# A change to a kernel

A Trainium2 kernel in raw Bass. Each change is traced through the code before it is run; then its result is given, and at the end why.

## The inputs

From the reference program:

~~~python
D_MODEL = 1024
BATCH = 1
SEQ = 512
DEPTH = 1
D_MIX = D_MODEL
D_REC = D_MIX // 2
D_ATT = D_MIX - D_REC
N_LRU_BLOCKS = 8
LRU_BLOCK = D_REC // N_LRU_BLOCKS
LRU_C = 8.0
CONV_WIDTH = 4
HEAD_DIM = 64
N_HEADS = D_ATT // HEAD_DIM
DILATED_PATTERNS = ((128, 1), (512, 4), (2048, 16))
ROPE_THETA = 10000.0
NORM_EPS = 1e-6
NEG_INF = -1e30
D_IN_PROJ = 2 * D_REC + 4 * D_ATT
SPLIT_IDX = (D_REC, 2 * D_REC, 2 * D_REC + D_ATT, 2 * D_REC + 2 * D_ATT, 2 * D_REC + 3 * D_ATT)
GRID_W = 64
CTX_LEN = 256
N_BRANCH = 3
BRANCH_WIDTH = D_MODEL // 2
POOL_WINDOWS = (2, 4, 8, 16)
POOL_GROUPS = len(POOL_WINDOWS)
POOL_GROUP_DIM = BRANCH_WIDTH // POOL_GROUPS
DIFF_HEAD_DIM = 64
DIFF_HEADS = BRANCH_WIDTH // (2 * DIFF_HEAD_DIM)
DIFF_V_DIM = 2 * DIFF_HEAD_DIM
DIFF_QK_WIDTH = DIFF_HEADS * 2 * DIFF_HEAD_DIM
DIFF_V_WIDTH = DIFF_HEADS * DIFF_V_DIM
ROPE_AXIS_FREQS = DIFF_HEAD_DIM // 4
Q_BLOCK = 128
RWKV_HEAD = 64
RWKV_HEADS = BRANCH_WIDTH // RWKV_HEAD
DECAY_LORA = 64
def setup_inputs(seed=0):
    out = dict(first_inputs(seed))
    for name, value in second_inputs(seed + 1).items():
        if name != "x":
            out[name + "_2"] = value
    return out
def setup_inputs(seed=0):
    import zlib
    import numpy as np
    out = dict(_drawn_inputs(seed))
    spreads = {}
    factors = {'conv_b': 3.531,
     'b_rg_a': 8.0,
     'b_rg_x': 8.0,
     'norm1_g_2': 4.24,
     'norm2_g_2': 3.234,
     'pool_scale_2': 3.405,
     'q_norm_g_2': 8.0,
     'k_norm_g_2': 8.0,
     'lambda_qk_2': 4.548,
     'subln_g_2': 27.596,
     'decay_w2_2': 6.55,
     'aaa_a0_2': 2.711,
     'aaa_a2_2': 3.628,
     'k_k_2': 22.417,
     'k_a_2': 3.399,
     'gn_w_2': 43.028,
     'gn_b_2': 64.0}
    for name, (base, spread) in spreads.items():
        noise = np.random.default_rng([zlib.crc32(name.encode()), seed]).standard_normal(out[name].shape)
        drawn = base * np.exp(spread * noise) if base else spread * noise
        out[name] = jnp.asarray(drawn.astype(out[name].dtype))
    for name, factor in factors.items():
        out[name] = (out[name] * factor).astype(out[name].dtype)
    return out
~~~

## The kernel

This version passes the check below. Parts that the changes do not touch are left out, as marked.

~~~python
import math
from contextlib import ExitStack
import numpy as np
import concourse.bass as bass
from concourse import mybir
F = mybir.dt.float32
I32 = mybir.dt.int32
U32 = mybir.dt.uint32
ALU = mybir.AluOpType
ACT = mybir.ActivationFunctionType
AX = mybir.AxisListType.X
D = 1024
S = 512
CTX = 256
NP = 16
NO = 8
# ... lines 17 to 61 left out
    def up(self, *name):
        self.n += 16
        self.at[name] = self.n
        return self.sem, 16
    def __getitem__(self, name):
        return self.sem, self.at.get(name if isinstance(name, tuple) else (name,), 0)
class Line:
# ... lines 69 to 73 left out
    def wait_ge(self, *tokens):
        for sem, value in tokens:
            if value > self.seen.get(id(sem), 0):
                self.seen[id(sem)] = value
                self.e.wait_ge(sem, value)
    def then_inc(self, *name):
        if not self.chain:
            self.ins.then_inc(self.sem, 1)
            self.n += 1
        assert self.dry or self.at[name] == self.n, name
        assert not self.dry or name not in self.at, name
        self.at[name] = self.n
        return self
    def mark(self, *name):
        self.at[name] = self.n
    def last(self):
        return self.sem, self.n
# ... lines 91 to 102 left out
    def dma(self, out, in_, signal):
        self.e.dma_start(out, in_).then_inc(*signal)
# ... lines 105 to 108 left out
    def tt(self, out, a, b, op):
        self.begins()
        return self.ends(self.e.tensor_tensor(out, a, b, op))
# ... lines 112 to 116 left out
    def stt(self, out, a, s, b, op0, op1):
        self.begins()
        return self.ends(self.e.scalar_tensor_tensor(out=out, in0=a, scalar=s, in1=b, op0=op0, op1=op1))
# ... lines 120 to 146 left out
    def act(self, out, a, func, **kw):
        self.begins()
        return self.ends(self.e.activation(out, a, func, **kw))
# ... lines 150 to 174 left out
    def free(self, token, *name):
        self.freed[name] = (token,)
# ... lines 177 to 189 left out
    def __init__(self, tile, n, top=0):
        self.t, self.n, self.top = tile, n, top
    def get(self, w, dt=None, **dims):
        a = self.t[:, self.top:self.top + w]
        self.top += w
        assert self.top <= self.n, (self.top, self.n)
        if dt is not None:
            a = a.bitcast(dt)
        if dims:
            names = " ".join(dims)
            a = a.rearrange(f"p ({names}) -> p {names}", **dims)
        return a
# ... lines 202 to 216 left out
class Stream:
    def __init__(self, bufs, counts, order):
        self.bufs, self.counts = bufs, counts
        self.slot = {c: n % len(bufs) for n, c in enumerate(order)}
        self.before = {c: order[n - len(bufs)] for n, c in enumerate(order) if n >= len(bufs)}
    def buf(self, c):
        return self.bufs[self.slot[c]]
    def count(self, c):
        return self.counts[self.slot[c]]
    def landed(self, c):
        return self.count(c)["w", c]
MAIN_CHUNKS = [0, 1, 2, 3, 6, 7, 8, 9, 10, 11, 4, 5, *range(14, 24), 12, 13, 24, 25, *range(26, 34), *range(40, 45)]
# ... lines 229 to 239 left out
def build(nc, T_):
# ... lines 241 to 243 left out
    mods2 = internal("mods2", (2, 6144))
    xd = internal("xd", (128, 4096))
# ... lines 246 to 248 left out
    fd = internal("fd", (2 * S, D))
    yd = internal("yd", (2 * S, D))
    ydv = yd.rearrange("(j t p) d -> j t p d", j=2, p=128)
    out_d = T_["out"].rearrange("o (t p) d -> p (o t) d", p=128)
    x_in = T_["x"].rearrange("o (t p) d -> p (o t) d", p=128)
    ctx_in = T_["ctx_2"].rearrange("o (t p) d -> p (o t) d", p=128)
    fdv = fd.rearrange("(j t p) d -> j p t d", j=2, p=128)
    ctx = ExitStack()
    with ctx:
# ... lines 258 to 261 left out
        T, V, A, G, Y = Line(sem("s_pe"), False), Line(sem("s_dve"), True), Line(sem("s_act"), True), \
            Line(sem("s_pool"), True), Line(sem("s_sp"), False)
        ps = Psum(PSUM)
        counts = []
        def dma(name):
            counts.append(Count(sem("d_" + name)))
            return counts[-1]
        d_par, d_cst, d_x, d_bias, d_lnc, d_pos, d_wbd, d_na = [
            dma(n) for n in ("par", "cst", "x", "bias", "lnc", "pos", "wbd", "na")]
# ... lines 271 to 278 stand in the diff
        d_b4 = [dma("b40"), dma("b41")]
        d_gs, d_gl = dma("gs"), [dma(f"gl{i}") for i in range(8)]
        d_y12, d_out = [dma(f"y12_{i}") for i in range(4)], dma("out")
        ar = Arena(A_, NCOL)
        wbufs = [ar.get(4096) for _ in range(3)]
        W = Stream(wbufs, [dma(f"w{i}") for i in range(3)], MAIN_CHUNKS)
# ... lines 285 to 289 left out
        mark0 = ar.top
        X, HT = ar.get(4096, t=4, d=1024), ar.get(4096, k=8, s=512)
        base = ar.top
        r0 = ar.get(4096)
        sg = r0[:, 0:24]
# ... lines 295 to 298 left out
        ht1 = [r0[:, 1024 * i:1024 * (i + 1)] for i in range(4)]
        XA, XC = ar.get(2064, m=4, s=516), ar.get(2048, m=4, s=512)
        dead = Arena(A_, 0, ar.top)
# ... lines 302 to 306 left out
        dead.n = ar.top
# ... lines 308 to 311 left out
        sl = [r0[:, 512 * i:512 * (i + 1)] for i in range(8)]
# ... lines 313 to 317 left out
        HCT = r0[:, 0:2048].rearrange("p (k s) -> p k s", k=8)
        ar.top = base + 2048
# ... lines 320 to 336 left out
        ar.top = mark2
# ... lines 338 to 341 left out
        mk_top = ar.top
# ... lines 343 to 348 left out
        ar.top = mark4
# ... lines 350 to 386 left out
        c4 = lambda n: slice(128 * n, 128 * n + 128)
# ... lines 388 to 390 left out
        assert b01_top >= mark4
        ar.top = b01_top
        B01, MG = ar.get(4096, b=2, m=4, s=512), ar.get(4096, m=8, s=512)
        gt = [HT[:, i, :] for i in range(8)]
        early = W.buf(42)[:, 0:2048].rearrange("p (m s) -> p m s", m=4)
        br = [early, B01[:, 1], B2]
        ar.top = mark2 + 10240
# ... lines 398 to 403 left out
        EF, DF, Gg, PT, R12, P12, Q12, H64, COL = [ar.get(8, t=4, e=2) for _ in range(9)]
# ... lines 405 to 407 left out
        OVi, OVx, cnt, ov, o1, onesr = [ar.get(32) for _ in range(6)]
        EID, EB = ar.get(16), ar.get(32)
        SUM = ar.get(160, t=5, e=32)
# ... lines 411 to 430 stand in the diff
        SGm, AC = [ar.get(512) for _ in range(2)], [ar.get(512) for _ in range(2)]
        ACT_T = [ar.get(512, k=4, s=128) for _ in range(2)]
# ... lines 433 to 443 stand in the diff
        wk = lambda c: W.buf(c).rearrange("p (k n) -> p k n", k=8)
        wq = lambda c: W.buf(c).rearrange("p (k n) -> p k n", k=4)
        q4 = lambda b: b.rearrange("p (q s) -> p q s", q=4)
        def load(c):
            if c in W.before:
                Y.wait_ge(T["w", W.before[c]])
            Y.dma(W.buf(c), T_["w"][c], W.count(c).up("w", c))
# ... lines 451 to 454 left out
        def modulation_row(j):
            T.wait_ge(V["cs"], W.landed(j), *ps.take(ALL8, "mr", j))
# ... lines 457 to 465 left out
        def turn8(name, n, h, ring):
            for half in range(2):
                T.wait_ge(*ps.take(ring, name, n, half))
                b = ps[name, n, half]
                for q in range(4):
                    T.tr(b[:, c4(q)], h[:, c4(4 * half + q)], ident)
                T.then_inc(name, n, half)
        def turn8_act(name, n, dst, i):
            A.wait_ge(T[name, n, 0])
            A.act(dst[:, 0:4, c4(i)], q4(ps[name, n, 0]), ACT.Copy).then_inc(name, n, 0)
# ... lines 476 to 480 left out
        def pre_sync():
            Y.dma(par, T_["params"], d_par.up("par"))
            Y.dma(cst, T_["consts"], d_cst.up("cst"))
            Y.dma(bias[0:18, :], T_["bias"], d_bias.up("bias"))
# ... lines 485 to 501 left out
        def pre_scalar():
            def row(j):
# ... lines 504 to 506 left out
                A.act(mrow[j % 3], ps["mr", j], ACT.Copy).then_inc("mr", j)
# ... lines 508 to 527 left out
        def pre_vector():
# ... lines 529 to 543 left out
            for i in range(4):
                V.ts(ht1[i], X[:, i, :], small1[:, 24 + i:25 + i], None, ALU.mult).then_inc("n1", i)
# ... lines 546 to 549 left out
            for j in (2, 3):
                columns(j)
                o = mods[:, 4 * j:4 * j + 4]
                V.stt(o, o, 1.0, P["npre"][:, 4 * j - 8:4 * j - 4], ALU.add, ALU.mult).then_inc("gmod", j)
# ... lines 554 to 563 left out
        def proj1_tensor():
# ... lines 565 to 570 left out
            for c, m in PROJ1:
                T.wait_ge(W.landed(c), *ps.take(ALL8, "p1", c, m))
# ... lines 573 to 583 left out
        def proj1_scalar():
# ... lines 585 to 587 left out
            for c, m in PROJ1:
# ... lines 589 to 592 left out
                if c == 6:
                    A.act(XA[:, m, 4:516], b, ACT.Copy).then_inc("xa", m)
# ... lines 595 to 597 left out
                elif c == 10:
                    A.act(VN[:, m, :], b, ACT.Copy).then_inc("v1", m)
# ... lines 600 to 648 left out
        def ada_tensor(j, q, ring):
            c, M = ada_chunk(j), ada_m(j)
            if q < 2:
                if q == 0:
                    T.wait_ge(W.landed(c), *ps.take(ring, "ada", j))
# ... lines 654 to 662 left out
        def ada_scalar(j, q):
            if q == 1:
# ... lines 665 to 669 left out
                A.act(mrow[j % 3], ps["ada", j], ACT.Copy).then_inc("adp", j)
                ps.free(A.last(), "ada", j)
            if q == 2:
                A.wait_ge(T["ads", j])
                A.act(mrow[j % 3][0:ada_m(j), :], ps["ads", j][0:ada_m(j), :], ACT.Copy).then_inc("ada", j)
# ... lines 675 to 701 left out
        def lru_scalar(x):
# ... lines 703 to 717 left out
            if x in (29, 30):
                A.wait_ge(V["ya", 3])
                for m in (2 * x - 58, 2 * x - 57):
                    if m > 1:
                        A.wait_ge(T["rs", m - 2])
                    A.act(tm[m % 2], XC[:, m, :], ACT.Square).then_inc("rsq", m)
# ... lines 724 to 744 left out
        def lru_vector(x):
# ... lines 746 to 760 left out
            if x % 7 == 5 and 0 <= m < 4:
                V.stt(tm[3], tm[3], 2.0, tm[4], ALU.mult, ALU.mult).then_inc("ms", m)
# ... lines 763 to 815 left out
        def att_scalar():
# ... lines 817 to 819 left out
            for x in range(len(IT1) + 3):
                if x < len(IT1):
# ... lines 822 to 827 left out
                    A.act(Pb[x % 3][:, 0:n], Sb[x % 3][:, 0:n], ACT.Exp, bias=st1[:, 56 + x % 3:57 + x % 3],
                          accum_out=st1[:, a:a + 1]).then_inc("p1", x)
                if 0 <= x - 2 < len(IT1):
# ... lines 831 to 834 left out
                    A.act(PTb[(x - 2) % 2][:, 0:n], ps["pt1", x - 2][:, 0:n], ACT.Copy).then_inc("pt1", x - 2)
# ... lines 836 to 845 left out
        def att_vector():
# ... lines 847 to 851 left out
            for x in range(len(IT1) + 3):
# ... lines 853 to 864 left out
                if 0 <= x - 3 < len(IT1) and IT1[x - 3][1] == 7:
# ... lines 866 to 878 left out
                    V.stt(y, y, st1[:, 48 + i:49 + i], nbb, ALU.mult, ALU.mult).then_inc("yb", i)
# ... lines 880 to 901 left out
        def out1_tensor():
            T.wait_ge(V["yan"])
            for i in range(4):
                for hf in range(2):
                    T.wait_ge(W.landed(12 + hf), V["ybt", i], *ps.take(ALL8, "mix", i, hf))
# ... lines 907 to 923 left out
        def out1_scalar():
# ... lines 925 to 928 left out
            for i in range(4):
# ... lines 930 to 934 left out
                A.act(msb[i % 2][:, 0:512], ps["mix", i, 0], ACT.Copy).then_inc("mix", i)
# ... lines 936 to 948 left out
        def out1_vector():
# ... lines 950 to 959 left out
            for i in range(4):
# ... lines 961 to 969 left out
                V.tt(X[:, i, :], X[:, i, :], mx, ALU.add).then_inc("x1", i)
# ... lines 971 to 991 left out
        def proj2_gpsimd():
# ... lines 993 to 998 left out
            G.wait_ge(V["b0", 3])
            G.dma(brd[0], B0.rearrange("p m s -> p (m s)"), d_br.up("b0"))
        def proj2_tensor():
# ... lines 1002 to 1016 left out
            for n, m in TILES2:
                c = CHUNK2[n]
                T.wait_ge(W.landed(c), *ps.take(ALL8, "p2", n, m))
# ... lines 1020 to 1031 left out
        def proj2_scalar():
            def normed(n, m):
# ... lines 1034 to 1039 left out
                A.act(sq_of[n](m), ps["p2", n, m][:, 0:w], ACT.Square).then_inc("sq", n, m)
                yield
                A.wait_ge(T["bs", n, m])
                A.act(sq_of[n](m), ps["bs", n, m][:, 0:w], ACT.Sqrt, bias=eps[:, 0:1], scale=1.0 / 64).then_inc("rt", n, m)
# ... lines 1044 to 1046 left out
            for n, m in TILES2:
                if n == "pool":
                    A.wait_ge(T["p2", n, m], V["pz"])
                    A.act(PP[:, m, 8:520], ps["p2", n, m], ACT.Copy).then_inc("pool", m)
# ... lines 1051 to 1055 left out
                elif n == "v":
                    A.wait_ge(T["p2", n, m])
                    A.act(VD[:, m, :], ps["p2", n, m], ACT.Copy).then_inc("v2", m)
# ... lines 1059 to 1064 left out
        def proj2_vector():
            def pooled(m):
# ... lines 1067 to 1082 left out
                V.ts(B0[:, m, :], ps["pw", m], P["pscale"][:, m:m + 1], None, ALU.mult).then_inc("b0", m)
                ps.free(V.last(), "pw", m)
            def normed(n, m):
                w, raw, sq = wide(n), raw_of[n](m), sq_of[n](m)
                yield
                V.wait_ge(A["rt", n, m])
                V.rec(sq, sq)
                V.stt(raw, ps["p2", n, m][:, 0:w], P["qn" if n == "q" else "kn"], sq, ALU.mult, ALU.mult).then_inc("nrm", n, m)
# ... lines 1091 to 1121 left out
        def diff_gpsimd():
            G.wait_ge(V["b1", 3])
# ... lines 1124 to 1156 left out
        def diff_scalar():
            A.wait_ge(T["end2"], V["end2"], d_br["b0"])
            for x in range(NX + 3):
                if x < NX:
                    o = 4 * (x % 2)
                    for mp in range(2):
# ... lines 1163 to 1165 left out
                        A.act(Pm[x % 3][mp], ps["s2", x, mp][:, 0:768], ACT.Exp, bias=st2[:, o + mp:o + mp + 1],
                              scale=0.125, accum_out=st2[:, 8 + o + mp:9 + o + mp]).then_inc("e2", x, mp)
                        ps.free(A.last(), "s2", x, mp)
                if 0 <= x - 2 < NX:
# ... lines 1170 to 1172 left out
                    A.act(AT[(x - 2) % 2], ps["pt2", x - 2][:, 0:768], ACT.Copy).then_inc("pt2", x - 2)
# ... lines 1174 to 1188 left out
        def diff_vector():
            def out(i):
                V.wait_ge(T["tb", i])
                V.cp(B1[:, :, c4(i)], q4(ps["tb", i])).then_inc("b1", i)
                ps.free(V.last(), "tb", i)
            for x in range(NX + 3):
# ... lines 1195 to 1203 left out
                if 0 <= x - 1 < NX:
                    o, p = 4 * ((x - 1) % 2), Pm[(x - 1) % 3]
                    rc = st2[:, 16 + o:18 + o]
# ... lines 1207 to 1210 left out
                    V.stt(p[0], p[0], rc[:, 0:1], p[1], ALU.mult, ALU.subtract).then_inc("mix2", x - 1)
                if x % 4 == 0 and x >= 8:
                    out((x - 8) // 4)
                if 0 <= x - 3 < NX and IT2[x - 3][1] == 3:
# ... lines 1215 to 1220 left out
                    V.stt(y, y, LAM1, SUB, ALU.mult, ALU.mult).then_inc("yd", i)
# ... lines 1222 to 1243 left out
        def proj3_tensor():
# ... lines 1245 to 1259 left out
            for c, m, fi in TILES3:
                T.wait_ge(W.landed(c))
# ... lines 1262 to 1280 left out
        def proj3_scalar():
# ... lines 1282 to 1290 left out
            def keys(m):
                A.wait_ge(V["kk0", m])
                A.act(kt[m % 2], KK[:, m, :], ACT.Square).then_inc("kq", m)
# ... lines 1294 to 1301 left out
            for c, m, fi in TILES3:
# ... lines 1303 to 1310 left out
                A.act(PR[fi % 2][:, 258:770], ps["p3", fi], ACT.Copy).then_inc("p3", fi)
# ... lines 1312 to 1413 left out
        def gate_scalar(j):
# ... lines 1415 to 1418 left out
            A.act(GO, ps["gt", n, m], ACT.Copy).then_inc("gt", n, m)
            ps.free(A.last(), "gt", n, m)
        half = lambda a, lv: a.rearrange("p h (b two m) -> p h b two m", two=2, m=1 << lv)
# ... lines 1422 to 1451 left out
        def finish_scalar(c, st, wait):
# ... lines 1453 to 1458 left out
            A.act(B2[:, :, c4(c - 2)], q4(ps["ft", c]), ACT.Copy).then_inc("b2", c)
# ... lines 1460 to 1489 left out
        def rec_tensor(step, d, n, h_, fin):
# ... lines 1491 to 1531 left out
            elif step[0] == "u":
                lv = int(step[1])
                T.wait_ge(V["xb", d, n, lv], *ps.take(ring, "lu", d, n, lv))
# ... lines 1535 to 1605 left out
        def rec_scalar(step, d, n, h_, fin):
# ... lines 1607 to 1618 left out
            elif step == "p2":
# ... lines 1620 to 1630 left out
                A.act(B.DD[n % 3].rearrange("p m c -> p (m c)").unsqueeze(2), B.Lr[:, :, 64 * (1 - d):64 * (1 - d) + 1],
                      ACT.Copy).then_inc("e", d, n)
            elif step == "kn":
                for j in range(2):
# ... lines 1635 to 1639 left out
                    A.act(B.KNB[n % 2][:, j, :], ps["kn", d, n, j], ACT.Copy).then_inc("kn", d, n, j)
# ... lines 1641 to 1654 left out
            elif step == "y":
                if lat(d, n) and not second(n):
                    A.wait_ge(T["y", d, n])
                    A.act(YS[:, c - 2, :], ps["y", d, n], ACT.Copy).then_inc("y", c)
# ... lines 1659 to 1689 left out
        def rec_vector(step, d, n, h_, fin):
# ... lines 1691 to 1749 left out
            elif step[0] == "x":
# ... lines 1751 to 1760 left out
                V.then_inc("xb", d, n, lv)
# ... lines 1762 to 1815 left out
        def merge_gpsimd():
            G.wait_ge(T["lu", 0, 5, 5], V["tu", 0, 5])
            G.dma(early.rearrange("p m s -> p (m s)"), brd[0], d_re0.up("b0"))
            for c in (40, 41):
                if c == 41:
                    G.wait_ge(*rend(0), *rend(1))
                G.wait_ge(T["w", W.before[c]])
                G.dma(W.buf(c), T_["w"][c], d_b4[c - 40].up("w"))
            G.dma(X.rearrange("p t d -> p (t d)"), xd, d_xb.up("x"))
            G.wait_ge(T["br0"], V["br0"], A["br0"])
# ... lines 1826 to 1831 left out
        def merge_tensor(last):
            for n, m in GJ:
                cb = 40 + n
                T.wait_ge(d_b4[n]["w"] if n < 2 else W.landed(cb), *ps.take(BRBANK, "br", n, m))
                if m == 0:
                    T.wait_ge(*([d_re0["b0"]], [d_re1["b1"]], [A["b2", c] for c in (2, 3, 4, 5)])[n])
# ... lines 1838 to 1844 left out
                if (n, m) == (1, 7):
                    T.mark("br0")
        def merge_scalar(last):
            A.wait_ge(*rend(0), *rend(1))
            for j, (n, m) in enumerate(GJ):
# ... lines 1850 to 1853 left out
                if (n, m) == (1, 7):
                    A.mark("br0")
        def merge_vector(last):
            V.wait_ge(*rend(0), *rend(1))
            for j, (n, m) in enumerate(GJ):
                if (n, m) == (2, 0):
                    V.mark("br0")
                    V.wait_ge(T["br0"], A["br0"])
# ... lines 1862 to 1865 left out
                    V.wait_ge(d_rt["tok"])
# ... lines 1867 to 1869 left out
                    V.stt(gs2, gs2, 1.0, n2, ALU.add, ALU.mult)
# ... lines 1871 to 1876 left out
                    V.tt(gg, gg, ps["br", n, m], ALU.mult)
                    ps.free(V.last(), "br", n, m)
                    V.tt(MG[:, m, :], MG[:, m, :], gg, ALU.add)
# ... lines 1880 to 1886 stand in the diff
        def route_tensor():
            def out(i, hf):
                T.wait_ge(W.landed(43 + hf), *ps.take(SIX, "ow", i, hf))
                for k in range(8):
                    T.mm(ps["ow", i, hf], MG[:, k, c4(i)], wk(43 + hf)[:, k, :], k == 0, k == 7)
                T.then_inc("ow", i, hf)
                if i == 3:
                    T.mark("w", 43 + hf)
            def logits(i):
                T.wait_ge(A["f4", i, 0], V["f4", i, 1], d_rt["wr"], *ps.take(SIX, "rt", i))
                for k in range(8):
                    T.mm(ps["rt", i][:, 0:36], HT[:, k, c4(i)], WRT[:, k, :], k == 0, k == 7)
                T.then_inc("rt", i)
# ... lines 1900 to 1903 left out
            def slots(i):
                for j in range(2):
                    T.wait_ge(V["slot", i, j])
                    T.mm(ps["slots"][:, 0:NP], at_row(i, j), in_pair(i, j), (i, j) == (0, 0), (i, j) == (3, 1))
            T.wait_ge(V["mg", 2, 7], *ps.take(SLOT, "slots"))
            for i in range(5):
# ... lines 1910 to 1913 left out
                if i:
                    T.wait_ge(V["h3", i - 1])
                    turn8("f4", i - 1, ht3[i - 1], SIX)
# ... lines 1917 to 1928 left out
        def over_slots_tensor(p):
            if p == 12:
                T.wait_ge(*ps.take(ALL8, "slots2"))
                for i in range(4):
                    for j in range(2):
                        T.wait_ge(V["slot2", i, j])
                        T.mm(ps["slots2"][:, 0:NO], at_row(i, j), in_over(i, j), (i, j) == (0, 0), (i, j) == (3, 1))
                T.then_inc("slots2")
        def route_scalar():
            ss = small
            for i in range(5):
                if i:
# ... lines 1941 to 1947 stand in the diff
            A.wait_ge(V["dif"])
            A.act(exd, dif, ACT.Exp).then_inc("exd")
# ... lines 1950 to 1962 stand in the diff
                xs = X[:, i, hf * 512:(hf + 1) * 512]
                V.wait_ge(T["ow", i, hf])
                V.tt(tt_[hf], ps["ow", i, hf], rowA[:, hf * 512:(hf + 1) * 512], ALU.mult)
                ps.free(V.last(), "ow", i, hf)
                V.wait_ge(d_xb["x"])
                V.tt(xs, xs, tt_[hf], ALU.add)
            def group(i):
                V.wait_ge(T["rt", i])
                V.cp(GP[:, i, 0:4], ps["rt", i][:, 0:4])
# ... lines 1972 to 1975 left out
                V.pred(LE[:, i, :], EQ[:, i, :].bitcast(U32), ps["rt", i][:, 4:36])
                ps.free(V.last(), "rt", i)
            def expert(i):
# ... lines 1979 to 1985 left out
                V.ts(H64[:, i, :], EF[:, i, :], NP - 0.5, 64.0, ALU.is_ge, ALU.mult)
                V.stt(COL[:, i, :], H64[:, i, :], -NP / 64.0, EF[:, i, :], ALU.mult, ALU.add)
                for j in range(2):
                    V.ts(in_pair(i, j), C["iota32"][:, 0:NP], COL[:, i, j:j + 1], TOKF[:, j, i:i + 1], ALU.is_equal, ALU.mult)
            def place(i):
# ... lines 1991 to 1997 left out
                for j in range(2):
                    V.ts(at_row(i, j), C["iota128"], P12[:, i, j:j + 1], None, ALU.is_equal).then_inc("slot", i, j)
                V.cp(RK[:, i, :], b)
                ps.free(V.last(), "rank", i)
            for i in range(5):
# ... lines 2003 to 2008 left out
                if i < 4:
                    out(i, 1)
                    V.then_inc("x2", i)
                if i:
                    group(i - 1)
                if i < 4:
                    V.wait_ge(A["ss", i])
                    V.rec(ss[:, 16 + i:17 + i], ss[:, 8 + i:9 + i])
                    V.stt(ht3[i], X[:, i, :], ss[:, 16 + i:17 + i], gs2, ALU.mult, ALU.mult)
                    V.tt(ht3[i], ht3[i], sh2, ALU.add).then_inc("h3", i)
# ... lines 2019 to 2022 left out
            V.ts(IDX[:, 0:NP], ps["slots"][:, 0:NP], float(NOBODY), None, ALU.add).then_inc("idx")
# ... lines 2024 to 2036 left out
            V.cp(Gg[:, :, 1], g2_).then_inc("gate")
# ... lines 2038 to 2041 left out
        def over_slots_vector():
# ... lines 2043 to 2060 left out
            V.stt(RK, Q_, -64.0, RK, ALU.mult, ALU.add)
            yield
            V.ts(EB, C["iota32"], NP - 0.5, 64.0 * NB - NP, ALU.is_ge, ALU.mult)
            V.tt(EB, EB, C["iota32"], ALU.add)
            V.tt(DM, Q_, bm(OVx, 4), ALU.add)
            V.ts(IN, DM, NO + 0.5, 64.0 * NB - NO, ALU.is_ge, ALU.mult)
            V.tt(DM, DM, IN, ALU.add)
            V.stt(DM, DM, NP - 1.0, bm(EB, 4), ALU.add, ALU.subtract)
# ... lines 2069 to 2071 left out
            V.stt(DM, RK, float(NB), DM, ALU.mult, ALU.add)
# ... lines 2073 to 2079 left out
            V.stt(DF, PT, -float(NB), DF, ALU.mult, ALU.add)
            for i in range(4):
                for j in range(2):
                    V.ts(at_row(i, j), C["iota128"], PT[:, i, j:j + 1], None, ALU.is_equal)
                    V.ts(in_over(i, j), C["iota32"][:, NP:NB], DF[:, i, j:j + 1], TOKF[:, j, i:i + 1], ALU.is_equal, ALU.mult)
# ... lines 2085 to 2088 left out
            V.wait_ge(T["slots2"])
            V.ts(IDX[:, NP:NB], ps["slots2"][:, 0:NO], float(NOBODY), None, ALU.add)
            V.mark("idx2")
            ps.free(V.last(), "slots2")
        end5 = lambda: (T["end5"], V["end5"], A["end5"], d_fd[1, 3])
        def experts_gpsimd():
            G.wait_ge(V["idx"], d_fd[1, 3], G["xg"])
            for p in range(NP + 3):
                if p < NP:
                    if p > 1:
# ... lines 2099 to 2116 stand in the diff
                T.wait_ge(*ps.take(ALL8, "tn", p, half_))
                for q in range(4):
                    T.tr(ps["tn", p, half_][:, c4(q)], XG[p % 2][:, c4(4 * half_ + q)], ident)
                T.then_inc("tn", p, half_)
        def expert_enter_tensor(T, V, ps, p, j, W_):
            w = [W_.buf((p, 2 * j + s)).rearrange("p (k n) -> p k n", k=8) for s in range(2)]
            T.wait_ge(W_.landed((p, 2 * j)), W_.landed((p, 2 * j + 1)), V["xt", p, 1], *ps.take(ALL8, "en", p, j))
            for k in range(8):
                for s in range(2):
                    r = slice(64 * s, 64 * s + 64)
                    T.mm(ps["en", p, j][r, :], XT[p % 2][:, k, r], w[s][:, k, :], k == 0, k == 7)
            T.then_inc("en", p, j)
            for q in (2 * j, 2 * j + 1):
                T.mark("we", (p, q))
        def expert_back_tensor(T, V, ps, p):
            T.wait_ge(V["ac", p], *ps.take(ALL8, "eb", p))
            for q in range(4):
                T.tr(ps["eb", p][:, c4(q)], AC[p % 2][:, c4(q)], ident)
# ... lines 2135 to 2142 stand in the diff
                        r = slice(64 * s, 64 * s + 64)
                        T.mm(ps["dn", p, hf][r, :], ACT_T[p % 2][:, k, r], w[s][:, k, hf * 512:(hf + 1) * 512], k == 0, k == 3)
                T.then_inc("dn", p, hf)
            for q in (4, 5):
                T.mark("we", (p, q))
        def experts_tensor(T, V, A, ps, W_, xg, n, over_slots=lambda p: None):
            expert_turn_tensor(T, ps, 0, xg[0]["xg", 0])
            for p in range(n + 1):
                if p < n:
                    expert_enter_tensor(T, V, ps, p, 0, W_)
                if p >= 1:
                    expert_back_tensor(T, V, ps, p - 1)
                if p < n:
                    expert_enter_tensor(T, V, ps, p, 1, W_)
                if p + 1 < n:
                    expert_turn_tensor(T, ps, p + 1, xg[(p + 1) % 2]["xg", p + 1])
# ... lines 2159 to 2165 stand in the diff
                    if p > 1:
                        V.wait_ge(T["en", p - 2, 1])
                    V.cp(XT[p % 2][:, 4 * half_:4 * half_ + 4, :], q4(ps["tn", p, half_])).then_inc("xt", p, half_)
                    ps.free(V.last(), "tn", p, half_)
            turn(0)
            for p in range(n + 1):
                if p < n:
                    V.wait_ge(A["sg", p])
                    V.tt(SGm[p % 2], SGm[p % 2], ps["en", p, 0], ALU.mult)
                    ps.free(V.last(), "en", p, 0)
                    V.wait_ge(T["en", p, 1])
                    if p > 1:
                        V.wait_ge(T["eb", p - 2])
                    V.tt(AC[p % 2], SGm[p % 2], ps["en", p, 1], ALU.mult).then_inc("ac", p)
                    ps.free(V.last(), "en", p, 1)
# ... lines 2181 to 2188 stand in the diff
                    if p > 1:
                        A.wait_ge(V["ac", p - 2])
                    A.act(SGm[p % 2], ps["en", p, 0], ACT.Sigmoid).then_inc("sg", p)
                if p >= 1:
                    A.wait_ge(T["eb", p - 1])
                    if p > 2:
# ... lines 2195 to 2207 stand in the diff
        def over_load(r, p, q):
            if (p, q) in WO.before:
                Y.wait_ge(oT["we", WO.before[p, q]])
            src = T_["w"][0] if Y.dry else T_["w"][bass.ds(r * 3 + (45 + q // 2), 1)][0]
            Y.dma(WO.buf((p, q)), src, WO.count((p, q)).up("w", (p, q)))
        def over_sync(e):
            Y.wait_ge(*end6())
            for p in range(NO + 1):
                r = [None if Y.dry else e.value_load(iov[0:1, j:j + 1], min_val=0, max_val=31) for j in (p, p + NO) if p < NO]
                for q in range(4 if p < NO else 0):
# ... lines 2218 to 2222 left out
            Y.wait_ge(d_yoo[0]["yo", NO - 2], d_yoo[1]["yo", NO - 1])
        def over_gpsimd(e):
            G.wait_ge(*end6())
            for p in range(NO + 3):
                if p < NO:
                    if p > 1:
# ... lines 2229 to 2235 stand in the diff
            oT.wait_ge(*end6())
            experts_tensor(oT, oV, oA, ops, WO, d_xgo, NO)
# ... lines 2238 to 2268 stand in the diff
                for j in range(2):
# ... lines 2270 to 2276 stand in the diff
                n.begin(e, False)
            lines[0].wait_ge(V["iov"])
            r = e.value_load(iovn[0:1, 0:1], min_val=0, max_val=2 * NO)
            with e.If(r > 0):
                over(e)
        def tensor_program(e):
            T.begin(e, e is None)
# ... lines 2284 to 2299 left out
            experts_tensor(T, V, A, ps, WE, d_xg, NP, over_slots_tensor)
            T.mark("end6")
            if e is None:
                oT.begin(None, True)
                over_tensor(None)
            else:
                fork(e, over_tensor, oT)
        def vector_program(e):
            V.begin(e, e is None)
# ... lines 2309 to 2316 left out
            fin = {}
            V.wait_ge(*end4())
            for step in ORDER:
# ... lines 2320 to 2326 stand in the diff
                over_vector(None)
            else:
                fork(e, over_vector, oV)
            tV.begin(e, e is None)
            tail_vector()
        def scalar_program(e):
            A.begin(e, e is None)
# ... lines 2334 to 2342 left out
            for i, step in enumerate(ORDER):
                rec_scalar(*step, fin)
                for j in GATE_END.get(i, ()):
# ... lines 2346 to 2352 stand in the diff
                over_scalar(None)
            else:
                fork(e, over_scalar, oA)
            tA.begin(e, e is None)
            tail_scalar()
        def gpsimd_program(e):
            G.begin(e, e is None)
# ... lines 2360 to 2370 left out
            if e is None:
                over_gpsimd(None)
            else:
                seen = dict(G.seen)
                G.wait_ge(V["iov"])
                r = e.value_load(iovn[0:1, 0:1], min_val=0, max_val=2 * NO)
# ... lines 2377 to 2379 left out
            tG.begin(e, e is None)
            tail_gpsimd()
        def sync_program(e):
            Y.begin(e, e is None)
# ... lines 2384 to 2489 left out
def mask_constants():
# ... lines 2491 to 2493 left out
    for d in range(2):
# ... lines 2495 to 2501 left out
        before = (t < s) if d == 0 else (t > s)
# ... lines 2503 to 2505 left out
def rope_constants():
    tok = np.arange(S)
    f = (10000.0 ** (-np.arange(16) / 16.0)).astype(np.float32)
    rows, cols = (tok // 64).astype(np.float32), (tok % 64).astype(np.float32)
# ... lines 2510 to 2555 left out
~~~

## The check

Each version is built for the chip and then run in the instruction-level simulator with its race detector on. The run must end, and the outputs must be finite and agree with the reference within bounds. A version can fail by a data race, a semaphore race, a deadlock, NaN or inf, wrong values, a read of memory that it has not written, or a refusal by the build. The simulator fills memory that was never written with NaN and refuses most reads of bytes that still belong to an earlier tile.

## Change 1, to the kernel above

~~~diff
--- before.py
+++ after.py
@@ -271,8 +271,8 @@
         d_mod = [dma(f"mod{i}") for i in range(3)]
         d_g1, d_n1, d_n3, d_tb, d_xd, d_br, d_rw, d_gn = [
             dma(n) for n in ("g1", "n1", "n3", "tb", "xd", "br", "rw", "gn")]
-        d_xb, d_re0, d_re1, d_rt, d_fd, d_rc = [
-            dma(n) for n in ("xb", "re0", "re1", "rt", "fd", "rc")]
+        d_xb, d_re0, d_re1, d_rt, d_fd, d_rc, d_xs, d_x2 = [
+            dma(n) for n in ("xb", "re0", "re1", "rt", "fd", "rc", "xs", "x2")]
         d_xg, d_yo = [dma("xg0"), dma("xg1")], [dma("yo0"), dma("yo1")]
         d_xgo, d_yoo = [dma("xgo0"), dma("xgo1")], [dma("yoo0"), dma("yoo1")]
         d_sp, d_kr, d_gw = [dma(f"sp{i}") for i in range(3)], [dma("kr0"), dma("kr1")], [dma(f"gw{i}") for i in range(3)]
@@ -411,20 +411,20 @@
         TOK, IDX = ar.get(4, I32), ar.get(NB, I32)
         keep = ar.top
         assert keep == mark2 + 10240 + SMALL, keep - mark2 - 10240
-        rowA, gs2, sh2, n2 = [ar.get(1024) for _ in range(4)]
-        sq3 = n2
-        WRT = ar.get(288, k=8, e=36)
-        assert ar.top <= mk_top
+        sh2, n2 = [r0[:, 1024 * i:1024 * i + 1024] for i in range(2)]
+        ROWS = n2
         ar.top = mark2 + 2048
         ht3 = [ar.get(1024) for _ in range(4)]
         tt_ = [ar.get(512) for _ in range(2)]
         ar.top = mark2 + 8192
         YO = [ar.get(1024) for _ in range(2)]
+        rowA, gs2 = YO
         ar.top = keep
         rest = [ar.get(4096) for _ in range(2)]
         assert ar.top == b01_top
         ar.top += 4096
         rest += [ar.get(4096), HT.rearrange("p k s -> p (k s)")]
+        WRT = ar.get(288, k=8, e=36)
         ar.top = mark2
         XG = [ar.get(1024) for _ in range(2)]
         XT = [ar.get(1024, k=8, s=128) for _ in range(2)]
@@ -433,11 +433,13 @@
         rowC = ar.get(1024)
         assert ar.top <= mark2 + 8192
         j0 = len(MAIN_CHUNKS) % 3
-        ebufs = [wbufs[j0], B01.rearrange("p b m s -> p (b m s)"), wbufs[(j0 + 1) % 3], wbufs[(j0 + 2) % 3], *rest]
+        ebufs = [*rest[0:2], wbufs[j0], B01.rearrange("p b m s -> p (b m s)"), wbufs[(j0 + 1) % 3], wbufs[(j0 + 2) % 3],
+                 rest[2], X.rearrange("p t d -> p (t d)"), rest[3]]
         def used(n):
             return [c for p in range(n + 1) for c in [(p, q) for q in range(4 if p < n else 0)] + [(p - 1, q) for q in (4, 5) if p]]
-        WE = Stream(ebufs, [dma(f"we{i}") for i in range(8)], used(NP))
+        WE = Stream(ebufs, [dma(f"we{i}") for i in range(9)], used(NP))
         WO = Stream(ebufs[0:6], [dma(f"wo{i}") for i in range(6)], used(NO))
+        X2 = ebufs[6].rearrange("p (t d) -> p t d", t=4)
         y12 = [[ebufs[i // 2][:, 1024 * (2 * (i % 2) + j):1024 * (2 * (i % 2) + j + 1)] for j in range(2)] for i in range(4)]
         hl = lambda k: HT[:, k, :]
         hc = lambda k: HCT[:, k, :]
@@ -1880,7 +1882,7 @@
                 V.then_inc("mg", n, m)
                 for g in last:
                     next(g, None)
-        at_row = lambda i, j: rowC[:, 512 * j + 128 * i:512 * j + 128 * i + 128]
+        at_row = lambda i, j: ROWS[:, 512 * j + 128 * i:512 * j + 128 * i + 128]
         in_pair = lambda i, j: (Q_, QP)[j].rearrange("p t e -> p (t e)")[:, NP * i:NP * i + NP]
         in_over = lambda i, j: (Q_, QP)[j].rearrange("p t e -> p (t e)")[:, NO * i:NO * i + NO]
         SIX, RANK, SLOT = (0, 1, 2, 3, 4, 5), (6,), (7,)
@@ -1941,7 +1943,7 @@
                     turn8_act("f4", i - 1, HT, i - 1)
                 if i < 4:
                     A.wait_ge(V["x2", i])
-                    A.act(sq3, X[:, i, :], ACT.Square, accum_out=ss[:, i:i + 1])
+                    A.act(ht3[i], X[:, i, :], ACT.Square, accum_out=ss[:, i:i + 1])
                     A.act(ss[:, 8 + i:9 + i], ss[:, i:i + 1], ACT.Sqrt, bias=eps[:, 0:1], scale=1.0 / D).then_inc("ss", i)
             A.wait_ge(V["gex"])
             A.act(gex, gex, ACT.Exp).then_inc("gex")
@@ -1950,13 +1952,16 @@
             A.mark("end5")
         def route_gpsimd():
             G.wait_ge(T["ow", 0, 0], V["mg", 2, 7])
+            G.dma(rowC, mods2[0, 5120:6144].partition_broadcast(128), d_rc.up("rowC"))
+            for i in range(4):
+                G.wait_ge(V["x2", i])
+                G.dma(xd[:, 1024 * i:1024 * (i + 1)], X[:, i, :], d_xs.up("x", i))
+                G.wait_ge(V["h3", i])
+                for j in range(2):
+                    G.dma(fdv[j, :, i, :], ht3[i], d_fd.up(j, i))
             for b in XG:
                 G.zero(b)
             G.mark("xg")
-            for i in range(4):
-                G.wait_ge(V["h3", i])
-                for j in range(2):
-                    G.dma(fdv[j, :, i, :], ht3[i], d_fd.up(j, i))
         def route_vector():
             ss = small
             def out(i, hf):
@@ -2099,18 +2104,25 @@
                         G.wait_ge(T["tn", p - 2, 1])
                     G.gather(XG[p % 2], fd, IDX[:, p:p + 1], d_xg[p % 2].up("xg", p))
                 if p > 2:
-                    G.wait_ge(A["yo", p - 3])
+                    G.wait_ge(V["yo", p - 3])
                     G.scatter(yd, IDX[:, p - 3:p - 2], YO[(p - 3) % 2], d_yo[(p - 3) % 2].up("yo", p - 3))
-                if p == NP - 1:
-                    G.wait_ge(T["slots2"])
-                    G.dma(rowC, mods2[0, 5120:6144].partition_broadcast(128), d_rc.up("rowC"))
+        def piece(p, q):
+            return 45 + 3 * (p + NP * (q % 2)) + q // 2
         def experts_sync():
-            free = [T["w", MAIN_CHUNKS[-3]], T["w", 41], T["w", MAIN_CHUNKS[-2]], T["w", MAIN_CHUNKS[-1]],
-                    T["rt", 3], T["rt", 3], T["ow", 3, 1], T["rt", 3]]
+            ended = (T["br0"], V["br0"], A["br0"])
+            free = [ended, ended, (T["w", MAIN_CHUNKS[-3]],), (T["w", 41],), (T["w", MAIN_CHUNKS[-2]],), (T["w", MAIN_CHUNKS[-1]],),
+                    (T["ow", 3, 1],), (V["h3", 3], d_xs["x", 3]), (T["rt", 3],)]
             for n, (p, q) in enumerate(used(NP)):
-                Y.wait_ge(free[n] if n < 8 else T["we", WE.before[p, q]])
-                chunk = 45 + 3 * (p + NP * (q % 2)) + q // 2
-                Y.dma(WE.buf((p, q)), T_["w"][chunk], WE.count((p, q)).up("w", (p, q)))
+                Y.wait_ge(*(free[n] if n < 9 else (T["we", WE.before[p, q]],)))
+                if (p, q) not in ((NP - 1, 4), (NP - 1, 5)):
+                    Y.dma(WE.buf((p, q)), T_["w"][piece(p, q)], WE.count((p, q)).up("w", (p, q)))
+            for hf in range(2):
+                for q in (4, 5):
+                    c = (NP - 1, q)
+                    half_of = lambda a: a.rearrange("p (k n) -> p k n", k=4)[:, :, 512 * hf:512 * hf + 512]
+                    Y.dma(half_of(WE.buf(c)), half_of(T_["w"][piece(*c)]), WE.count(c).up("w", c) if hf else WE.count(c).up("half", c))
+            Y.wait_ge(T["we", (NP - 3, 5)])
+            Y.dma(ebufs[6], xd, d_x2.up("x"))
         def expert_turn_tensor(T, ps, p, xg):
             T.wait_ge(xg)
             for half_ in range(2):
@@ -2135,8 +2147,10 @@
             T.then_inc("eb", p)
         def expert_leave_tensor(T, A, ps, p, W_):
             w = [W_.buf((p, 4 + s)).rearrange("p (k n) -> p k n", k=4) for s in range(2)]
-            T.wait_ge(W_.landed((p, 4)), W_.landed((p, 5)), A["act", p])
+            parted = W_ is WE and p == NP - 1
+            T.wait_ge(A["act", p])
             for hf in range(2):
+                T.wait_ge(*[W_.count((p, q))["half", (p, q)] if parted and hf == 0 else W_.landed((p, q)) for q in (4, 5)])
                 T.wait_ge(*ps.take(ALL8, "dn", p, hf))
                 for k in range(4):
                     for s in range(2):
@@ -2159,7 +2173,7 @@
                 over_slots(p)
                 if p >= 1:
                     expert_leave_tensor(T, A, ps, p - 1, W_)
-        def experts_vector(T, V, A, ps, n, over_slots=iter(())):
+        def experts_vector(T, V, A, ps, n, yo, over_slots=iter(())):
             def turn(p):
                 for half_ in range(2):
                     V.wait_ge(T["tn", p, half_])
@@ -2181,8 +2195,17 @@
                 if p + 1 < n:
                     turn(p + 1)
                 if p:
+                    if p > 2:
+                        V.wait_ge(yo[(p - 1) % 2]["yo", p - 3])
+                    V.wait_ge(d_rc["rowC"])
+                    for hf in range(2):
+                        V.wait_ge(T["dn", p - 1, hf])
+                        cols = slice(512 * hf, 512 * hf + 512)
+                        V.tt(YO[(p - 1) % 2][:, cols], ps["dn", p - 1, hf], rowC[:, cols], ALU.mult)
+                        ps.free(V.last(), "dn", p - 1, hf)
+                    V.mark("yo", p - 1)
                     next(over_slots, None)
-        def experts_scalar(T, V, A, ps, n, yo):
+        def experts_scalar(T, V, A, ps, n):
             for p in range(n + 1):
                 if p < n:
                     A.wait_ge(T["en", p, 0])
@@ -2195,13 +2218,6 @@
                         A.wait_ge(T["dn", p - 3, 1])
                     A.act(ACT_T[(p - 1) % 2], q4(ps["eb", p - 1]), ACT.Copy).then_inc("act", p - 1)
                     ps.free(A.last(), "eb", p - 1)
-                    if p > 2:
-                        A.wait_ge(yo[(p - 1) % 2]["yo", p - 3])
-                    for hf in range(2):
-                        A.wait_ge(T["dn", p - 1, hf])
-                        A.act(YO[(p - 1) % 2][:, hf * 512:(hf + 1) * 512], ps["dn", p - 1, hf], ACT.Copy)
-                        ps.free(A.last(), "dn", p - 1, hf)
-                    A.mark("yo", p - 1)
         end6 = lambda: (T["end6"], V["end6"], A["end6"], G["end6"], d_yo[0]["yo", NP - 2], d_yo[1]["yo", NP - 1])
         oT, oV, oA, oG = Line(sem("o_pe"), False), Line(sem("o_dve"), True), Line(sem("o_act"), True), Line(sem("o_pool"), True)
         ops = Psum(PSUM)
@@ -2229,7 +2245,7 @@
                         G.wait_ge(oT["tn", p - 2, 1])
                     G.gather(XG[p % 2], fd, IDX[:, NP + p:NP + p + 1], d_xgo[p % 2].up("xg", p))
                 if p > 2:
-                    G.wait_ge(oA["yo", p - 3])
+                    G.wait_ge(oV["yo", p - 3])
                     G.scatter(yd, IDX[:, NP + p - 3:NP + p - 2], YO[(p - 3) % 2], d_yoo[(p - 3) % 2].up("yo", p - 3))
             G.wait_ge(oT["end"], oV["end"], oA["end"], d_yoo[0]["yo", NO - 2], d_yoo[1]["yo", NO - 1])
         def over_tensor(e):
@@ -2238,31 +2254,30 @@
             oT.mark("end")
         def over_vector(e):
             oV.wait_ge(*end6())
-            experts_vector(oT, oV, oA, ops, NO)
+            experts_vector(oT, oV, oA, ops, NO, d_yoo)
             oV.mark("end")
         def over_scalar(e):
             oA.wait_ge(*end6())
-            experts_scalar(oT, oV, oA, ops, NO, d_yoo)
+            experts_scalar(oT, oV, oA, ops, NO)
             oA.mark("end")
             oA.wait_ge(d_yoo[0]["yo", NO - 2], d_yoo[1]["yo", NO - 1])
         tV, tA, tG = Line(sem("t_dve"), True), Line(sem("t_act"), True), Line(sem("t_pool"), True)
         def tail_gpsimd():
             for i in (0, 2):
-                tG.wait_ge(tV["y", i])
-                tG.tt(X[:, i, :], X[:, i, :], y12[i][0], ALU.add).then_inc("x3", i)
+                tG.wait_ge(tV["y", i], d_x2["x"])
+                tG.tt(X2[:, i, :], X2[:, i, :], y12[i][0], ALU.add).then_inc("x3", i)
         def tail_scalar():
             for i in range(4):
                 tA.wait_ge(d_y12[i][1], V["gate"])
                 tA.act(y12[i][0], y12[i][0], ACT.Identity, scale=Gg[:, i, 0:1]).then_inc("y", i)
         def tail_vector():
-            tV.wait_ge(d_rc["rowC"])
+            tV.wait_ge(d_x2["x"])
             for i in range(4):
                 b0, b1 = y12[i]
                 tV.wait_ge(tA["y", i], d_y12[i][1])
-                tV.stt(b0, b1, Gg[:, i, 1:2], b0, ALU.mult, ALU.add)
-                tV.tt(b0, b0, rowC, ALU.mult).then_inc("y", i)
+                tV.stt(b0, b1, Gg[:, i, 1:2], b0, ALU.mult, ALU.add).then_inc("y", i)
                 if i % 2:
-                    tV.tt(X[:, i, :], X[:, i, :], b0, ALU.add).then_inc("x3", i)
+                    tV.tt(X2[:, i, :], X2[:, i, :], b0, ALU.add).then_inc("x3", i)
         def tail_sync():
             Y.wait_ge(*end6())
             for i in range(4):
@@ -2270,7 +2285,7 @@
                     Y.dma(y12[i][j], ydv[j, i], d_y12[i].up(j))
             for i in range(4):
                 Y.wait_ge(tV["x3", i] if i % 2 else tG["x3", i])
-                Y.dma(out_d[:, i, :], X[:, i, :], d_out.up(i))
+                Y.dma(out_d[:, i, :], X2[:, i, :], d_out.up(i))
             Y.wait_ge(d_out[3])
         def fork(e, over, *lines):
             for n in lines:
@@ -2320,7 +2335,7 @@
                 rec_vector(*step, fin)
             merge_vector([fin[0, 5], fin[1, 5]])
             route_vector()
-            experts_vector(T, V, A, ps, NP, over_slots_vector())
+            experts_vector(T, V, A, ps, NP, d_yo, over_slots_vector())
             V.mark("end6")
             if e is None:
                 oV.begin(None, True)
@@ -2346,7 +2361,7 @@
                     gate_scalar(j)
             merge_scalar([fin[0, 5], fin[1, 5]])
             route_scalar()
-            experts_scalar(T, V, A, ps, NP, d_yo)
+            experts_scalar(T, V, A, ps, NP)
             A.mark("end6")
             if e is None:
                 oA.begin(None, True)
~~~

### Trace

1. The hunks, in order.
 - New DMA counts `d_xs` and `d_x2`.
 - `sh2`, `n2` and `ROWS` move to `r0`; `rowA`, `gs2` become the `YO` buffers; `WRT` moves behind the MG area.
 - `ebufs` is reordered to nine entries, X included; `X2 = ebufs[6]`.
 - `at_row` uses `ROWS`; the Square scratch becomes `ht3[i]`.
 - `route_gpsimd` loads `rowC` early and saves X to `xd`.
 - `experts_sync` has new free tokens, splits the last two pieces into halves and reloads `xd`.
 - `expert_leave_tensor` waits per half.
 - The `dn` evacuation moves from Scalar to Vector, multiplied by `rowC`.
 - The tail uses `X2` and drops the `rowC` multiply.

2. Layout above `mark2`: XG 0..2048, XT 2048..4096, SGm 4096..5120, AC 5120..6144, ACT_T 6144..7168, rowC 7168..8192, YO 8192..10240. `ht3` is 2048..6144 and `tt_` 6144..7168. Early `rowC` therefore overlaps neither. Its only former user in routing, `at_row`, now lives in r0 columns 1024..2048. `n2` shares those columns, but its read in `V.stt(gs2, gs2, 1.0, n2, ...)` precedes the at_row writes on the same engine, whose `Line` is chained, so that each Vector instruction waits for the one before. The overlap closes.

3. Square scratch: Scalar writes `ht3[i]` after `V["x2", i]`, and Vector writes `ht3[i]` only after `A["ss", i]`. The DMA to `fdv` waits on `V["h3", i]`. No reader sees the squares.

4. Is X saved before a weight overwrites it? Each store waits `V["x2", i]` and raises `d_xs` to 16, 32, 48, 64. Slot 7 waits `V["h3", 3], d_xs["x", 3]`, which is the full 64, so all four stores have landed. Vector's h3 follows Scalar's Square of X through `A["ss", 3]`. Reusing `xd` is ordered because `x2` follows the wait on `d_xb["x"]`. This closes.

5. Stream slots with nine buffers: n = 0..3 are (0,0)..(0,3); for p >= 1 the base is 4+6(p-1). A middle trip, p=8, starts at n=46, slot 1, and waits for the piece nine earlier. The last pieces are (15,4) at n=94, slot 4, and (15,5) at n=95, slot 5. Slot 6 is last used at n=87. Base 82 belongs to p=14, so n=87 is (13,5). `Y.wait_ge(T["we", (NP - 3, 5)])` names exactly that piece before the reload of `X2`. WO takes only `ebufs[0:6]`, so X2 survives the overflow branch.

6. The new free tokens: MG (slot 6) waits for `T["ow", 3, 1]`, HT (slot 8) for `T["rt", 3]`, and `rest[0:2]` for the three `br0` marks. `len(MAIN_CHUNKS)` is 39, j0 = 0, and wbufs[0] last holds chunk 42, which matches `MAIN_CHUNKS[-3]`. Whether B2 or a merge temporary lies inside `rest[0:2]`, or in the new rowA and gs2 columns, rests on left-out lines.

7. Vector evacuation: for p-1 it waits on `yo[(p - 1) % 2]["yo", p - 3]`, the previous scatter from the same YO buffer. First trips p = 1, 2 need no wait; p = 16 waits for yo 13. `rowC` is waited for. Vector reading PSUM and SBUF into SBUF is a permitted pairing. Gather and scatter tokens follow `V["yo"]` and `oV["yo"]`. Multiplying by rowC before the gate weighting commutes with the later per-token scale and sum, so values agree.

8. Can Vector's new wait on dn close a cycle with `over_slots_tensor`? At p = 12 Tensor waits for slot2 before leave(11), while Vector waits for dn 11 before its twelfth generator step. So slot2 must come in step 11 or earlier. If ALL8 rotates, the bank of slots2 also returns at dn0 of 12, requiring its release by step 12. Most yields are left out, so this remains possible but unestablished.

9. The halves: for the last two pieces Y issues, per hf,
 `Y.dma(half_of(WE.buf(c)), half_of(T_["w"][piece(*c)]), WE.count(c).up("w", c) if hf else WE.count(c).up("half", c))`.
 Slots 4 and 5 each have one semaphore. Slot 4 has carried n = 4, 13, ..., 85, ten loads, so it stands at 160; the half brings 176 and the final part 192. Slot 5 has n = 5, ..., 86, also ten loads, hence the same values. The byte ranges are columns 0..511 and 512..1023 of each k, disjoint and jointly complete.

10. What separates the two transfers on slot 4? Y issues half(15,4), half(15,5), then second(15,4), second(15,5), with no wait between. Both transfers of (15,4) are in flight together and add to the same semaphore. Tensor waits at hf == 0 for `W_.count((p, q))["half", (p, q)]`, which is 176.

11. Can 176 be reached before the first half has landed? The Trainium skill's DMA page states that each of up to 16 engines adds its own 1, that engines finish independently, and that two in-flight DMAs on one semaphore can satisfy the earlier threshold with the later DMA's increments. Twelve from the first plus four from the second reach 176 with four engines' shares of the first half missing. The queue being Y for both gives no completion order, by the same page.

12. Does another wait close it? Before the hf = 0 matmul, Tensor waits only for `A["act", p]`, the half counts and a bank. `A["act", 15]` concerns the transposed activations, not Y's transfers. The 192 wait comes only at hf = 1, after the hf = 0 matmuls have read the weights. Nothing delays the second transfer until Tensor has passed 176. The wait at 176 can thus be met by different increments.

13. Other shared counts for contrast: `d_xs` and `d_fd` are waited on only at their final value here, and `d_y12[i]` at its second increment. Those waits need every increment and are unambiguous.

14. Weighing: the intermediate wait on the slot 4 and 5 semaphores is visible and unordered on every schedule. The step 8 cycle and step 6 overlaps depend on absent lines. The forecast is a semaphore race at the half waits of the sixteenth pair.

Verdict before the run: it fails with a semaphore race (chance of passing: 24 in 100).

### Result

The version failed with a semaphore race.

~~~text
SemaphoreRace: PE (I-7612) waits for semaphore $171 d_we4 >= 176, which can be met by SP (I-14902) (incremented it to 176) and also by SP (I-14904) (incremented it to 192): on hardware the wait may pass after either.
~~~

## Trying a fix

Step 11 found it: on `d_we4`, PE waits for 176, the first half of (15, 4), which I-14902 raises and I-14904 can help meet on its way to 192. The first halves need counts of their own; slot 5 has the same slip.

~~~diff
--- before.py
+++ after.py
@@ -439,4 +439,5 @@
             return [c for p in range(n + 1) for c in [(p, q) for q in range(4 if p < n else 0)] + [(p - 1, q) for q in (4, 5) if p]]
         WE = Stream(ebufs, [dma(f"we{i}") for i in range(9)], used(NP))
+        d_wh = [dma(f"weh{i}") for i in range(2)]
         WO = Stream(ebufs[0:6], [dma(f"wo{i}") for i in range(6)], used(NO))
         X2 = ebufs[6].rearrange("p (t d) -> p t d", t=4)
@@ -2121,5 +2122,5 @@
                     c = (NP - 1, q)
                     half_of = lambda a: a.rearrange("p (k n) -> p k n", k=4)[:, :, 512 * hf:512 * hf + 512]
-                    Y.dma(half_of(WE.buf(c)), half_of(T_["w"][piece(*c)]), WE.count(c).up("w", c) if hf else WE.count(c).up("half", c))
+                    Y.dma(half_of(WE.buf(c)), half_of(T_["w"][piece(*c)]), WE.count(c).up("w", c) if hf else d_wh[q - 4].up("half", c))
             Y.wait_ge(T["we", (NP - 3, 5)])
             Y.dma(ebufs[6], xd, d_x2.up("x"))
@@ -2151,5 +2152,5 @@
             T.wait_ge(A["act", p])
             for hf in range(2):
-                T.wait_ge(*[W_.count((p, q))["half", (p, q)] if parted and hf == 0 else W_.landed((p, q)) for q in (4, 5)])
+                T.wait_ge(*[d_wh[q - 4]["half", (p, q)] if parted and hf == 0 else W_.landed((p, q)) for q in (4, 5)])
                 T.wait_ge(*ps.take(ALL8, "dn", p, hf))
                 for k in range(4):
~~~

Each first half now has a semaphore that only it raises, to 16, and each second half takes its slot's count from 160 to 176. Tensor waits for both in turn, so every wait needs all its increments. Two more semaphores are used; they likely fit. The overlaps of step 6 rest on left-out lines and could still show, which is the main doubt. Chance of passing: 86 in 100.

The patched version passed the check.

The run confirms that with `d_wh` the race is gone and no further fault shows in the simulator; the patched version was not run on a chip. The patch cures the fault for both slots and adds no wait between the halves, so their overlap stays. It gives up nothing but two semaphores. Slot 5 was not tested alone.

## Why change 1 failed

The rule that decides: an increment that a wait did not count is safe if it is ordered after that wait, or after the increments that the wait counted. The second half was ordered after neither. The Trainium skill's DMA page asks for one semaphore per in-flight slot.

Before the change each piece was one DMA, and the next load of its buffer waited for `T["we", WE.before[p, q]]`, which Tensor reaches only after the landing wait. A chip could start the `hf == 0` matmuls with some partitions still holding the buffer's previous piece, giving wrong values (not run).

The trace in hindsight. The forecast before the run was right. Steps 9 to 12 decided it, and they hold. The patched version passes with the buffer moves, the `X2` reload and the Vector evacuation unchanged. That settles the doubts of step 6 (overlaps in `rest[0:2]`, `rowA`, `gs2`) and step 8 (a possible cycle over slots2) as far as the simulator shows. Both rested on left-out lines. Step 7 is wrong in one clause: only the scatters wait for `V["yo", p - 3]` or `oV["yo", p - 3]`; the gathers wait for `T["tn", p - 2, 1]` or `oT["tn", p - 2, 1]`. The verdict does not rest on it. The race on slot 5 is computed from step 9's counts, not named by the message.

To carry over. When one DMA is split in two so that a consumer can start on the first part, check whether the wait for that part is an intermediate value of a semaphore that the second part also increments, with that increment ordered neither after the wait nor after the increments that the wait counted. Issue from one queue does not make that value safe.
